# A change to a kernel

A Trainium2 kernel in Tile. Each change is traced through the code before it is run; then its result is given, and at the end why.

## The inputs

From the reference program:

~~~python
D_MODEL = 1024
BATCH = 1
SEQ = 1024
DEPTH = 1
DEC_BATCH = 1
DEC_SEQ = 64
PAST_LEN = 512
CHUNK = 64
Q_BLOCK = 128
NORM_EPS = 1e-6
SSM_D_INNER = 2 * D_MODEL
SSM_HEAD_DIM = 64
SSM_HEADS = SSM_D_INNER // SSM_HEAD_DIM
SSM_GROUPS = 4
SSM_HEADS_PER_GROUP = SSM_HEADS // SSM_GROUPS
SSM_D_STATE = 128
SSM_CONV = 4
SSM_CONV_DIM = SSM_D_INNER + 2 * SSM_GROUPS * SSM_D_STATE
DT_MIN = 1e-3
DT_MAX = 1e-1
ATT_HEADS = 8
ATT_HEAD_DIM = 64
ATT_QK_WIDTH = 2 * ATT_HEADS * ATT_HEAD_DIM
ATT_V_WIDTH = ATT_HEADS * 2 * ATT_HEAD_DIM
ROPE_THETA = 500000.0
ROT_DIM = ATT_HEAD_DIM // 4
D_FF = 2816
FFN_CONV = 3
IN_SIZES = (SSM_D_INNER, SSM_CONV_DIM, SSM_HEADS, ATT_QK_WIDTH, ATT_QK_WIDTH, ATT_V_WIDTH, D_MODEL, D_MODEL)
IN_WIDTH = sum(IN_SIZES)
kernel_name = "hybrid_ssd_diffattn_convffn_stream_step"
~~~

The reference program's inputs, by name, type and shape:

~~~text
x_prompt: float32 [1, 1024, 1024]
x_sample: float32 [1, 64, 1024]
cache_k: float32 [1, 1, 512, 16, 64]
cache_v: float32 [1, 1, 512, 8, 128]
state_ssm: float32 [1, 1, 32, 64, 128]
state_ssm_conv: float32 [1, 1, 3, 3072]
state_ffn_conv: float32 [1, 1, 2, 2816]
norm_mix_w: float32 [1, 1024]
w_in: float32 [1, 1024, 10272]
ssm_conv_w: float32 [1, 4, 3072]
ssm_conv_b: float32 [1, 3072]
ssm_dt_bias: float32 [1, 32]
ssm_a_log: float32 [1, 32]
ssm_d: float32 [1, 32]
ssm_norm_w: float32 [1, 2048]
q_norm_w: float32 [1, 64]
k_norm_w: float32 [1, 64]
lambda_q1: float32 [1, 64]
lambda_k1: float32 [1, 64]
lambda_q2: float32 [1, 64]
lambda_k2: float32 [1, 64]
subln_w: float32 [1, 128]
w_branch_ssm: float32 [1, 2048, 1024]
w_branch_attn: float32 [1, 1024, 1024]
w_out: float32 [1, 1024, 1024]
norm_ffn_w: float32 [1, 1024]
w_up: float32 [1, 1024, 5632]
ffn_conv_w: float32 [1, 3, 2816]
ffn_conv_b: float32 [1, 2816]
w_down: float32 [1, 2816, 1024]
~~~

## The kernel

This version passes the check below. Parts that the changes do not touch are left out, as marked.

~~~python
import math
from itertools import chain
from contextlib import ExitStack
import concourse.bass as bass
import concourse.tile as tile
from concourse import mybir
from concourse._compat import with_exitstack
F32 = mybir.dt.float32
R32 = mybir.dt.float32r
AF = mybir.ActivationFunctionType
ALU = mybir.AluOpType
AX = mybir.AxisListType
PSUM = bass.MemoryType.PSUM
DRAM = bass.MemoryType.DRAM
P = 128
D = 1024
KT = D // P
TP, TS = 1024, 64
T = TP + TS
PAST = 512
WIDE = ((0, 384), (384, 384), (768, 320))
EPS = 1e-6
LAMBDA_INIT = 0.8 - 0.6 * math.exp(0.0)
NEG = -1.0e30
DFF = 2816
FT = DFF // P
HALF = T // 2
NORM = (128, 256, 256, 256, 192)
LN_EXP = "natural_log_exp_and_others"
DOWN = (4, 4, 4, 4, 3, 3)
FPADW = 2 + TP + 2 + TS
FCONVW = FPADW - 2
CONV_TILES = 24
B_Q, B_K, B_V, B_Z, B_X, B_G = 0, 8, 16, 20, 36, 60
WMAX = 4 * (256 + 16)
ATT_ORDER = (7, 0, 6, 1, 5, 2, 8, 4, 3)
BG = 4
LAG = 2
QR = 10
QSQ = 1
BF = 3
GATE_AT = 2
UPB = 5
NXR = 4
NSQ = 3
QUICK = 400
AT = 4
AHEAD_IN = 100
AHEAD = 100
ZR = 3
ATT_STEPS = 1.9
SCAN_STEPS = 2.5
SPLIT = 5
BRANCH_AT = 9
def group(g):
    return 16 + g, 20 + g, *range(4 * g, 4 * g + 4)
ORDER = (("z", range(4)), ("c", group(0)), ("g", range(15, -1, -1)), ("c", group(1)), ("c", group(2)),
         ("z", range(4, 8)), ("c", group(3)), ("z", range(8, 16)))
O_MIX, O_FFN, O_CW, O_CB, O_SN, O_D = 0, 8, 16, 112, 136, 152
O_QN, O_KN, O_FW, O_FB, O_CS = 168, 176, 184, 250, 272
O_FS, O_DTB, O_AL, O_SUB, O_LAM = 344, 388, 420, 452, 580
N_PRM = 836
@with_exitstack
def hybrid_layer(ctx: ExitStack, tc: tile.TileContext, xT, prm, cst, rope, wvd, win, wbs, wba, wout, wup, wdn,
                 ckT, cv, st0, yT, kT, v, ssm, conv, ffn):
    nc = tc.nc
    V, S, G, PE = nc.vector, nc.scalar, nc.gpsimd, nc.tensor
    act = S.activation
    load = nc.sync.dma_start
    dram = ctx.enter_context(tc.tile_pool(name="dram", bufs=1, space=DRAM))
    cp = ctx.enter_context(tc.tile_pool(name="cp", bufs=1))
    def scratch(name, shape, dt=F32):
        return dram.tile(shape, dt, name=name, tag=name)
# ... lines 74 to 81 left out
    par = cp.tile([P, N_PRM], F32, name="par")
    con = cp.tile([P, 4 * P], F32, name="con")
    ident, ones, tri, blk = (con[:, i * P : (i + 1) * P] for i in range(4))
    eps_t = cp.tile([P, 1], F32, name="eps_t")
    V.memset(eps_t, EPS)
    def col(o):
        return par[:, o : o + 1]
    pm = ctx.enter_context(tc.tile_pool(name="pm", bufs=2, space=PSUM))
    more, at_bank = None, 0
    def acc(w):
        nonlocal at_bank
        at_bank = (at_bank + 1) % 5
        pool, tag = (more, "mx") if more is not None and at_bank < 3 else (pm, "mm")
        t = pool.tile([P, 512], F32, name=tag, tag=tag)
        return t[:, :w]
    wp = tc.alloc_tile_pool(name="wp", bufs=1, side="right")
    xn_pool = tc.alloc_tile_pool(name="xn", bufs=1, side="right")
    xn_hi = xn_pool.tile([P, KT, T], R32, name="xn_hi")
    xn_lo = xn_pool.tile([P, KT, T], R32, name="xn_lo")
    extra, turn, ahead, quick = None, 0, AHEAD_IN, QUICK
    def weights(block, k, m, pool=None):
        nonlocal turn
        if pool is None:
            turn = (turn + 1) % 3
        p, b = (pool, 1) if pool is not None else (extra, 1) if extra is not None and turn == 0 else (wp, 2)
        w = p.tile([P, WMAX], F32, name="w_f", tag="w_f", bufs=b)
        hi = p.tile([P, WMAX], R32, name="w_hi", tag="w_hi", bufs=b)
        lo = p.tile([P, WMAX], R32, name="w_lo", tag="w_lo", bufs=b)
        w, hi, lo = (t[:, : k * m].rearrange("p (k m) -> p k m", k=k) for t in (w, hi, lo))
        with tc.high_priority(ahead):
            load(out=w, in_=block.rearrange("p (k m) -> p k m", k=k))
            S.copy(hi, w)
            V.tensor_tensor(out=lo, in0=w, in1=hi, op=ALU.subtract)
        return hi, lo
    def product(ps, terms):
        n = len(terms)
        for i, (a_hi, a_lo, b_hi, b_lo) in enumerate(terms):
            PE.matmul(ps, a_hi, b_hi, start=i == 0, stop=False)
            PE.matmul(ps, a_hi, b_lo, start=False, stop=False)
            PE.matmul(ps, a_lo, b_hi, start=False, stop=i == n - 1)
    def project(block, evac):
        w_hi, w_lo = weights(block, KT, P)
        for c, w in WIDE:
            ps = acc(w)
            product(ps, [(w_hi[:, k], w_lo[:, k], xn_hi[:, k, c : c + w], xn_lo[:, k, c : c + w]) for k in range(KT)])
            with tc.high_priority(quick or ahead):
                evac(ps, c, w)
            yield
    def branch(stage, pair, src, wts, g0, add, out):
        def octet():
            return [br.tile([P, 8, HALF], R32, name=n, tag=n, bufs=2) for n in ("b_hi", "b_lo")]
        def bring(c, k, hi, lo):
            if stage is None:
                for u, t in enumerate((hi, lo)):
                    load(out=t[:, k].bitcast(F32), in_=src[D * u + P * k : D * u + P * (k + 1), c : c + HALF])
                return
            for a in (0, HALF // 2):
                q = slice(a, a + HALF // 2)
                t = stage()
                load(out=t, in_=src[P * k : P * (k + 1), c + a : c + a + HALF // 2])
                S.copy(hi[:, k, q], t)
                V.tensor_tensor(out=lo[:, k, q], in0=t, in1=hi[:, k, q], op=ALU.subtract)
        parts = [octet(), None]
        for k in range(8):
            bring(0, k, *parts[0])
        for x, c in enumerate((0, HALF)):
            hi, lo = parts[x]
            if x == 0:
                parts[1] = octet()
            for m in range(KT):
                r = slice(P * m, P * (m + 1))
                two = pair()
                gt, at = two[:, :HALF], two[:, HALF:T]
                first = load(out=gt, in_=g_sc[g0 + P * m : g0 + P * (m + 1), c : c + HALF])
                if add is not None:
                    load(out=at, in_=add[r, c : c + HALF])
                w_hi, w_lo = weights(wts[m], KT, P)
                if x == 0 and m >= LAG:
                    with tc.issue_after(first.ins):
                        for k in range(8 * (m - LAG) // (8 - LAG), 8 * (m - LAG + 1) // (8 - LAG)):
                            bring(HALF, k, *parts[1])
                for a in (0, HALF // 2):
                    q = slice(a, a + HALF // 2)
                    ps = acc(HALF // 2)
                    product(ps, [(w_hi[:, k], w_lo[:, k], hi[:, k, q], lo[:, k, q]) for k in range(KT)])
                    with tc.high_priority(ahead):
                        V.scalar_tensor_tensor(gt[:, q], gt[:, q], 1.0, ps, ALU.add, ALU.mult)
                if add is not None:
                    V.tensor_tensor(out=gt, in0=gt, in1=at, op=ALU.add)
                out(m, c, gt)
                yield
    def store(dst):
        return lambda m, c, t: load(out=dst[P * m : P * (m + 1), c : c + HALF], in_=t)
    def run(gen):
        for _ in gen:
            pass
    def rstd_of(pool, out, mean, w, tag, scale=1.0, top=384):
        t = [pool.tile([P, top], F32, name=f"{tag}{i}", tag=f"{tag}{i}") for i in range(2)]
        u, r = (x[: out.shape[0], :w] for x in t)
        act(u, mean, AF.Ln, bias=eps_t[: out.shape[0]], scale=scale)
        act(r, u, AF.Exp, scale=-0.5)
        V.tensor_scalar(u, mean, -0.5 * scale, -0.5 * EPS, ALU.mult, ALU.add)
        V.tensor_tensor(out=u, in0=u, in1=r, op=ALU.mult)
        V.tensor_tensor(out=u, in0=u, in1=r, op=ALU.mult)
        V.scalar_tensor_tensor(out, u, 1.5, r, ALU.add, ALU.mult)
    dq = tc.alloc_tile_pool(name="dq", bufs=1)
    dt_tok, dtw, nacum, decs = (dq.tile([P, 9, 32], F32, name=n) for n in ("dt_tok", "dtw", "nacum", "decs"))
    conv_o = dq.tile([P, CONV_TILES, 6], F32, name="conv_o")
    s1 = ExitStack()
    ps1 = s1.enter_context(tc.tile_pool(name="ps1", bufs=1, space=PSUM))
    more = s1.enter_context(tc.tile_pool(name="psx", bufs=3, space=PSUM))
    def stat(w):
        t = ps1.tile([P, 512], F32, name="st", tag="st", bufs=3)
        return t[:, :w]
    st = tc.alloc_tile_pool(name="st", bufs=1, side="right")
    extra = tc.alloc_tile_pool(name="wx1", bufs=1, side="right")
    first = tc.alloc_tile_pool(name="wx0", bufs=1, side="right")
    with tc.tile_pool(name="nx", bufs=1) as nx:
        S.preload_act_table_set(LN_EXP)
        c = 0
        for x, w in enumerate(NORM):
            xc = nx.tile([P, KT, max(NORM)], F32, name="xc", tag="xc", bufs=3)
            ps = stat(w)
            for k in range(KT):
                load(out=xc[:, k, :w], in_=xT[:, k, c : c + w])
                if x == 0 and k == 3:
                    load(out=con, in_=cst)
            if x == 0:
                load(out=par, in_=prm)
            for k in range(KT):
                sq = nx.tile([P, max(NORM)], F32, name="nsq", tag="nsq", bufs=NSQ)
                if k % 2:
                    (G if x else V).tensor_tensor(out=sq[:, :w], in0=xc[:, k, :w], in1=xc[:, k, :w], op=ALU.mult)
                else:
                    act(sq[:, :w], xc[:, k, :w], AF.Square)
                PE.matmul(ps, ones, sq[:, :w], start=k == 0, stop=k == KT - 1)
            rs = nx.tile([P, max(NORM)], F32, name="nrs", tag="nrs", bufs=2)
            rstd_of(nx, rs[:, :w], ps, w, "nn", 1.0 / D, max(NORM))
            for k in range(KT):
                xr = nx.tile([P, max(NORM)], F32, name="nxr", tag="nxr", bufs=NXR)
                (G if k % 3 == 2 else V).tensor_tensor(out=xr[:, :w], in0=xc[:, k, :w], in1=rs[:, :w], op=ALU.mult)
                act(xn_hi[:, k, c : c + w], xr[:, :w], AF.Copy, scale=col(O_MIX + k))
                V.scalar_tensor_tensor(xn_lo[:, k, c : c + w], xr[:, :w], col(O_MIX + k), xn_hi[:, k, c : c + w], ALU.mult, ALU.subtract)
            c += w
    def staged(name):
        return st.tile([P, 384], F32, name=name, tag="zr", bufs=ZR)
    def values(f, dt=None, pools=(None, None)):
        m = 256 if dt is None else 272
        w2 = [weights(win[B_V + 2 * f - 4 + u] if dt is None else wvd[2 * f + u], 4, m, pools[u]) for u in range(2)]
        for i in range(9):
            n = min(P, T - i * P)
            ps = acc(m)[:n]
            product(ps, [(xn_hi[:, k, P * i : P * i + n], xn_lo[:, k, P * i : P * i + n],
                          w2[k // 4][0][:, k % 4], w2[k // 4][1][:, k % 4]) for k in range(KT)])
            vo = staged("vo")[:, :256]
            with tc.high_priority(quick or ahead):
                S.copy(vo[:n], ps[:, :256])
                if dt is not None:
                    V.tensor_tensor(out=dt[:n, i, 16 * f : 16 * f + 16], in0=ps[:, 256:],
                                    in1=par[:n, O_DTB + 16 * f : O_DTB + 16 * f + 16], op=ALU.add)
            load(out=v[P * i : P * i + n, 256 * f : 256 * (f + 1)], in_=vo[:n])
            yield
    V.memset(dtw[TS:, 8], 0.0)
    two = [values(0, dtw), values(1, dtw, (extra, first))]
    for _ in range(9):
        for u in two:
            next(u)
    quick = None
    first.release()
    with tc.tile_pool(name="qk", bufs=1) as qk:
        rp = qk.tile([P, 2, T], F32, name="rp")
        load(out=rp, in_=rope)
        wq8 = qk.tile([P, 8], F32, name="wq8")
        V.tensor_scalar_mul(wq8, par[:, O_QN : O_QN + 8], 0.125)
        def row(name, w=T):
            t = qk.tile([P, T], F32, name=name, tag="qr", bufs=QR)
            return t[:, :w]
        def split_out(src, j, n, to):
            hi = qk.tile([P, T], R32, name="qh", tag="qh", bufs=2)[:, :n]
            lo = qk.tile([P, T], R32, name="ql", tag="ql", bufs=2)[:, :n]
            S.copy(hi, src)
            V.tensor_tensor(out=lo, in0=src, in1=hi, op=ALU.subtract)
            for u, t in enumerate((hi, lo)):
                load(out=to[D * u + P * j : D * u + P * (j + 1), :], in_=t.bitcast(F32))
        def heads(blk0, wcol, to, plain):
            ss = row("ss")
            rows = [row("qr") for _ in range(KT)]
            def block(j):
                r = rows[j]
                def evac(ps, c, w):
                    S.copy(r[:, c : c + w], ps)
                    if j == 0:
                        act(ss[:, c : c + w], ps, AF.Square)
                    else:
                        sq = qk.tile([P, 384], F32, name="qsq", tag="qsq", bufs=QSQ)
                        act(sq[:, :w], ps, AF.Square)
                        V.tensor_tensor(out=ss[:, c : c + w], in0=ss[:, c : c + w], in1=sq[:, :w], op=ALU.add)
                return project(win[blk0 + j], evac)
            tiles = [block(j) for j in range(KT)]
            run(chain(*tiles))
            rs = qk.tile([P, T], F32, name="qrs", tag="qrs")
            for c, w in WIDE:
                ps = stat(w)
                PE.matmul(ps, blk, ss[:, c : c + w], start=True, stop=True)
                rstd_of(qk, rs[:, c : c + w], ps, w, "qn", 1.0 / 64)
            def finish(j):
                if plain is not None:
                    load(out=plain[P * j : P * (j + 1), :], in_=rows[j])
                split_out(rows[j], j, T, to)
            for j in range(2, KT):
                V.scalar_tensor_tensor(rows[j], rows[j], wcol(j), rs, ALU.mult, ALU.mult)
                finish(j)
            for j in range(2):
                V.scalar_tensor_tensor(rows[j], rows[j], wcol(j), rs, ALU.mult, ALU.mult)
            for c in (0, T // 2):
                cs = slice(c, c + T // 2)
                t1 = qk.tile([P, T // 2], F32, name="t1", tag="t1")
                t2 = qk.tile([P, T // 2], F32, name="t2", tag="t2")
                x1, x2, co, si = rows[0][:, cs], rows[1][:, cs], rp[:, 0, cs], rp[:, 1, cs]
                V.tensor_tensor(out=t1, in0=x2, in1=si, op=ALU.mult)
                V.tensor_tensor(out=t2, in0=x1, in1=si, op=ALU.mult)
                V.tensor_tensor(out=x1, in0=x1, in1=co, op=ALU.mult)
                V.tensor_tensor(out=x1, in0=x1, in1=t1, op=ALU.subtract)
                V.tensor_tensor(out=x2, in0=x2, in1=co, op=ALU.mult)
                V.tensor_tensor(out=x2, in0=x2, in1=t2, op=ALU.add)
            for j in range(2):
                finish(j)
        def steps():
            small = lambda n: qk.tile([P, 9, 32], F32, name=n, tag=n)
            da, e, t, t2 = (small(n) for n in ("da", "de", "dt", "dt2"))
            u = dtw
            act(e, u, AF.Abs)
            act(e, e, AF.Exp, scale=-1.0)
            V.tensor_scalar_add(t, e, 2.0)
            V.reciprocal(t, t)
            V.tensor_tensor(out=t, in0=t, in1=e, op=ALU.mult)
            V.tensor_tensor(out=t2, in0=t, in1=t, op=ALU.mult)
            V.tensor_scalar(e, t2, 1.0 / 17, None, ALU.mult)
            for n in (15, 13, 11, 9, 7, 5, 3):
                V.scalar_tensor_tensor(e, e, 1.0 / n, t2, ALU.add, ALU.mult)
            V.scalar_tensor_tensor(e, e, 1.0, t, ALU.add, ALU.mult)
            V.tensor_scalar_max(u, u, 0.0)
            V.scalar_tensor_tensor(dt_tok, e, 2.0, u, ALU.mult, ALU.add)
            an = qk.tile([P, 32], F32, name="an")
            act(an, par[:, O_AL : O_AL + 32], AF.Exp)
            V.scalar_tensor_tensor(da, dt_tok, -1.0, an.unsqueeze(1).to_broadcast([P, 9, 32]), ALU.mult, ALU.mult)
            V.memset(da[TS:, 8, :], 0.0)
            flat = lambda x: x.rearrange("p a b -> p (a b)")
            pa = stat(288)
            PE.matmul(pa, tri, flat(da), start=True, stop=True)
            V.tensor_scalar(flat(nacum), pa, -1.0, None, ALU.mult)
            pl = stat(288)
            PE.matmul(pl, ones, flat(da), start=True, stop=True)
            act(flat(decs), pl, AF.Exp)
            V.tensor_tensor(out=flat(dtw), in0=pl, in1=flat(nacum), op=ALU.add)
            act(dtw, dtw, AF.Exp)
            V.tensor_tensor(out=dtw, in0=dtw, in1=dt_tok, op=ALU.mult)
            af, ef = row("af")[:32], row("ef")[:32]
            for c, w in WIDE:
                pf = stat(512)
                for i in range(c // P, -(-(c + w) // P)):
                    n = min(P, T - i * P)
                    PE.matmul(pf[:32, i * P - c : i * P - c + n], da[:n, i], tri[:n, :n], start=True, stop=True)
                V.tensor_copy(af[:, c : c + w], pf[:32, :w])
                act(ef[:, c : c + w], pf[:32, :w], AF.Exp)
            load(out=a_sc, in_=af)
            load(out=e_sc, in_=ef)
        steps()
        heads(B_Q, lambda j: wq8[:, j : j + 1], q_st, None)
        run(values(2))
        run(values(3))
        for j in range(KT):
            ck = row("ck", PAST)
            load(out=ck, in_=ckT[P * j : P * (j + 1), :])
            split_out(ck, j, PAST, c_st)
        heads(B_K, lambda j: col(O_KN + j), k_st, kT)
    s1.close()
    more = None
    ahead = AHEAD
    extra.release()
    extra = None
    cv_pool = tc.alloc_tile_pool(name="cv", bufs=1, side="right")
    def gate_tiles(tiles):
        for j in tiles:
            def evac(ps, c, w):
                gt = staged("gt")[:, :w]
                act(gt, ps, AF.Tanh, scale=0.5)
                load(out=g_sc[P * j : P * (j + 1), c : c + w], in_=gt)
            yield from project(win[B_G + j], evac)
    def z_tiles(tiles):
        for j in tiles:
            def evac(ps, c, w):
                zr = staged("zr")[:, :w]
                S.copy(zr, ps)
                load(out=z_sc[P * j : P * (j + 1), c : c + w], in_=zr)
            yield from project(win[B_Z + j], evac)
    def conv_tiles(tiles):
        for f in tiles:
            tail = None
            def evac(ps, c, w):
                nonlocal tail
                n = min(w, TP - c)
                pre = cv_pool.tile([P, 387], F32, name="pre", tag="pre", bufs=2)
                cc = cv_pool.tile([P, 384], F32, name="cc", tag="cc", bufs=3)
                if tail is None:
                    G.memset(pre[:, 0:3], 0.0)
                else:
                    G.tensor_copy(pre[:, 0:3], tail)
                S.copy(pre[:, 3 : 3 + n], ps[:, :n])
                tail, m = pre[:, n : n + 3], w
                if n < w:
                    m = w + 3
                    G.tensor_copy(pre[:, n + 3 : n + 6], par[:, O_CS + 3 * f : O_CS + 3 * f + 3])
                    S.copy(pre[:, n + 6 : w + 6], ps[:, n:])
                    G.tensor_copy(conv_o[:, f, 0:3], tail)
                    G.tensor_copy(conv_o[:, f, 3:6], pre[:, w + 3 : w + 6])
                cw = lambda i: col(O_CW + 4 * f + i)
                act(cc[:, :m], pre[:, :m], AF.Identity, bias=col(O_CB + f), scale=cw(0))
                for i in range(1, 4):
                    V.scalar_tensor_tensor(cc[:, :m], pre[:, i : i + m], cw(i), cc[:, :m], ALU.mult, ALU.add)
                load(out=x_sc[P * f : P * (f + 1), c : c + n], in_=cc[:, :n])
                if n < w:
                    load(out=x_sc[P * f : P * (f + 1), c + n : c + w], in_=cc[:, n + 3 : m])
            yield from project(win[B_X + f], evac)
    def stream():
        for kind, which in ORDER:
            yield from {"c": conv_tiles, "z": z_tiles, "g": gate_tiles}[kind](which)
    filler, spare = stream(), 0.0
    def fill(rate):
        nonlocal spare
        spare += rate
        while spare >= 1:
            next(filler, None)
            spare -= 1
    with tc.tile_pool(name="at", bufs=1) as at, tc.tile_pool(name="psa", bufs=1, space=PSUM) as pa:
        lam = at.tile([P, 4], F32, name="lam")
        lt = at.tile([P, 512], F32, name="lt", tag="a_t", bufs=AT)[:, :64]
        wsub = at.tile([P, P], F32, name="wsub")
        V.tensor_scalar_mul(wsub, par[:, O_SUB : O_SUB + P], 1.0 - LAMBDA_INIT)
        for i in range(2):
            a = O_LAM + 128 * i
            V.tensor_tensor(out=lt, in0=par[:, a : a + 64], in1=par[:, a + 64 : a + 128], op=ALU.mult)
            V.reduce_sum(lam[:, i : i + 1], lt, axis=AX.X)
            act(lam[:, i : i + 1], lam[:, i : i + 1], AF.Exp)
        nlam = at.tile([P, 1], F32, name="nlam")
        V.tensor_tensor(out=nlam, in0=lam[:, 1:2], in1=lam[:, 0:1], op=ALU.subtract)
        V.tensor_scalar_add(nlam, nlam, -LAMBDA_INIT)
        def head_tiles(h):
            def fetch(name, n, b, parts):
                t = at.tile([P, n], R32, name=name, tag=name, bufs=b)
                for lo, src in parts:
                    load(out=t[lo : lo + src.shape[0]].bitcast(F32), in_=src)
                return t
            by_head = lambda d: [d.rearrange("(x h) t -> h x t", h=16)[2 * h + c] for c in range(2)]
            q, k, ck = by_head(q_st), by_head(k_st), by_head(c_st)
# ... lines 437 to 441 left out
            v_t = at.tile([P, 9, P], F32, name="v_t", tag="v_t", bufs=2)
            load(out=v_t[:, :8], in_=v[0:TP, P * h : P * (h + 1)].rearrange("(a p) e -> p a e", p=P))
            load(out=v_t[:TS, 8], in_=v[TP:T, P * h : P * (h + 1)])
            cv_t = at.tile([P, 4, P], F32, name="cv_t", tag="cv_t", bufs=1)
            load(out=cv_t, in_=cv[:, P * h : P * (h + 1)].rearrange("(a p) e -> p a e", p=P))
            return q_t, kh_t, kl_t, ch_t, cl_t, v_t, cv_t
        def attend(h, i, tiles, o_t, ssq, s0):
            q_t, kh_t, kl_t, ch_t, cl_t, v_t, cv_t = tiles
            n = min(P, T - i * P)
            nk = P * (i + 1) if i < 8 else PAST + TS
            sm = at.tile([P, 2], F32, name="sm", tag="sm", bufs=3)
            mx = at.tile([P, 2], F32, name="mx", tag="mx", bufs=3)
            both = None
            sc = []
            for c in range(2):
                if nk <= 512:
                    if both is None:
                        both = pa.tile([P, 1024], F32, name="sc", tag="sc", bufs=2)
                    ps = both[:, 512 * c : 512 * c + 512]
                else:
                    ps = pa.tile([P, 1024], F32, name="sc", tag="sc", bufs=2)
                sc.append(ps)
                for a in range(0, nk, 512):
                    b = min(512, nk - a)
                    if i < 8:
                        r_hi, r_lo = kh_t[c][:, a : a + b], kl_t[c][:, a : a + b]
                    elif a == 0:
                        r_hi, r_lo = ch_t[c], cl_t[c]
                    else:
                        r_hi, r_lo = kh_t[c][:, TP:T], kl_t[c][:, TP:T]
                    lhs = q_t[c][:, P * i : P * i + n]
                    PE.matmul(ps[:n, a : a + b], lhs, r_hi, start=True, stop=False)
                    PE.matmul(ps[:n, a : a + b], lhs, r_lo, start=False, stop=True)
                if both is None:
                    if i < 8:
                        V.memset(ps[0:64, nk - 64 : nk], NEG)
                    V.tensor_reduce(out=mx[:n, c : c + 1], in_=ps[:n, :nk], axis=AX.X, op=ALU.max, negate=True)
            if both is not None:
                b3 = both.rearrange("p (c k) -> p c k", c=2)
                V.memset(b3[0:64, :, nk - 64 : nk], NEG)
                V.tensor_reduce(out=mx[:n], in_=b3[:n, :, :nk], axis=AX.X, op=ALU.max, negate=True)
            pr = []
            for c in range(2):
                p_t = at.tile([P, 1024], F32, name="p_t", tag="p_t", bufs=4)
                dst = s0[:n, i : i + 1] if c == 0 else sm[:n, 0:1]
                act(p_t[:n, :nk], sc[c][:n, :nk], AF.Exp, bias=mx[:n, c : c + 1], accum_out=dst)
                pr.append(p_t)
            V.reciprocal(sm[:n, 1:2], sm[:n, 0:1])
            V.scalar_tensor_tensor(sm[:n, 1:2], sm[:n, 1:2], nlam[:n], s0[:n, i : i + 1], ALU.mult, ALU.mult)
            V.scalar_tensor_tensor(pr[1][:n, :nk], pr[1][:n, :nk], sm[:n, 1:2], pr[0][:n, :nk], ALU.mult, ALU.add)
            yield
            a_t = []
            nb = -(-nk // P)
            for b0 in range(0, nb, 4):
                pt = pa.tile([P, 512], F32, name="pt", tag="pt", bufs=2)
                a4 = at.tile([P, 512], F32, name="a_t", tag="a_t", bufs=AT)
                a_t.append(a4)
                full = 0
                for b in range(b0, min(nb, b0 + 4)):
                    kw = min(P, nk - b * P)
                    PE.transpose(pt[:kw, (b - b0) * P : (b - b0) * P + n], pr[1][:n, b * P : b * P + kw], ident[:n, :n])
                    full += kw == P
                m3 = lambda x, k: x.rearrange("p (a b) -> p a b", b=P)[:, :k, :n]
                if full:
                    if (i + b0 // 4) % 2:
                        S.copy(m3(a4, full), m3(pt, full))
                    else:
                        V.tensor_copy(m3(a4, full), m3(pt, full))
                else:
                    V.tensor_copy(a4[:TS, :n], pt[:TS, :n])
            po = pa.tile([P, 512], F32, name="po", tag="pt", bufs=2)
            for b in range(nb):
                kw = min(P, nk - b * P)
                if i < 8:
                    rhs = v_t[:, b]
                elif b < 4:
                    rhs = cv_t[:, b]
                else:
                    rhs = v_t[:TS, 8]
                PE.matmul(po[:n, :P], a_t[b // 4][:kw, b % 4 * P : b % 4 * P + n], rhs, start=b == 0, stop=b == nb - 1)
            S.copy(o_t[:n, i], po[:n, :P])
            act(po[:n, P : 2 * P], po[:n, :P], AF.Square, accum_out=ssq[:n, i : i + 1])
            yield
        def head_out(h, o_t, ssq, s0):
            ms, rs, t0, t1 = (at.tile([P, 9], F32, name=n, tag=n, bufs=2) for n in ("ms", "ors", "on0", "on1"))
            V.tensor_tensor(out=ms, in0=s0, in1=s0, op=ALU.mult)
            V.tensor_scalar(ms, ms, EPS * 128, None, ALU.mult)
            V.tensor_tensor(out=ms, in0=ms, in1=ssq, op=ALU.add)
            act(t0, ms, AF.Ln, scale=1.0 / 128)
            act(t0, t0, AF.Exp, scale=-0.5)
            V.tensor_scalar(ms, ms, -0.5 / 128, None, ALU.mult)
            V.tensor_tensor(out=ms, in0=ms, in1=t0, op=ALU.mult)
            V.tensor_tensor(out=t1, in0=ms, in1=t0, op=ALU.mult)
            V.scalar_tensor_tensor(rs, t1, 1.5, t0, ALU.add, ALU.mult)
            for b0 in range(0, 9, 4):
                pt = pa.tile([P, 512], F32, name="pt2", tag="pt", bufs=2)
                top = min(9, b0 + 4)
                for i in range(b0, top):
                    n = min(P, T - i * P)
                    V.scalar_tensor_tensor(o_t[:n, i], o_t[:n, i], rs[:n, i : i + 1], wsub[:n], ALU.mult, ALU.mult)
                    PE.transpose(pt[:, (i - b0) * P : (i - b0) * P + n], o_t[:n, i], ident[:n, :n])
                w = min(T, top * P) - b0 * P
                hi, lo = (at.tile([P, 512], R32, name=n, tag="a_t", bufs=AT)[:, :w] for n in ("oh", "ol"))
                S.copy(hi, pt[:, :w])
                V.tensor_tensor(out=lo, in0=pt[:, :w], in1=hi, op=ALU.subtract)
                for u, t in enumerate((hi, lo)):
                    load(out=o_sc[D * u + P * h : D * u + P * (h + 1), b0 * P : b0 * P + w], in_=t.bitcast(F32))
        late = []
        for h in range(8):
            tiles = head_tiles(h)
            o_t = at.tile([P, 9, P], F32, name="o_t", tag="o_t", bufs=2)
            ssq = at.tile([P, 9], F32, name="ssq", tag="ssq", bufs=2)
            s0 = at.tile([P, 9], F32, name="s0", tag="s0", bufs=2)
            V.memset(ssq, 1.0)
            V.memset(s0, 1.0)
            last = None
            for x, i in enumerate(ATT_ORDER):
                unit = attend(h, i, tiles, o_t, ssq, s0)
                next(unit)
                if last is not None:
                    run(last)
                last = unit
                for f in late:
                    f()
                late = []
                fill(ATT_STEPS)
            run(last)
            late = [lambda h=h, o=o_t, q=ssq, s=s0: head_out(h, o, q, s)]
        late[0]()
    with tc.tile_pool(name="sp", bufs=1) as sp, tc.tile_pool(name="pss", bufs=1, space=PSUM) as pss:
        def fetch(g, c, w):
            t = sp.tile([P, 10, 384], F32, name="in", tag="in", bufs=2)
            four = slice(4 * P * g, 4 * P * (g + 1))
            for u in range(2):
                load(out=t[:, u, :w], in_=x_sc[P * (16 + 4 * u + g) : P * (17 + 4 * u + g), c : c + w])
            for u, d in ((2, x_sc), (6, z_sc)):
                load(out=t[:, u : u + 4, :w], in_=d[four, c : c + w].rearrange("(j p) t -> p j t", p=P))
            return t
        def gate(t, w, after=None):
            with tc.issue_after(after.ins) if after is not None else ExitStack():
                for u in range(0, 10, SPLIT):
                    last = act(t[:, u : u + SPLIT, :w], t[:, u : u + SPLIT, :w], AF.Silu)
            with tc.issue_after(last.ins):
                S.preload_act_table_set(LN_EXP)
            return t[:, 0:2], t[:, 2:6], t[:, 6:10, :w]
        def step(g, ch, o, bx, xs, y, state):
            L = P if ch < 8 else TS
            c0, cs = P * ch, slice(o, o + L)
            h8 = slice(8 * g, 8 * g + 8)
            bc = sp.tile([P, 8, P], F32, name="bc", tag="bc", bufs=3)
            load(out=bc[:, :, :L], in_=a_sc[h8, c0 : c0 + L].unsqueeze(0).to_broadcast([P, 8, L]))
            e2 = sp.tile([P, 4, P], F32, name="e2", tag="e2", bufs=2)
# ... lines 594 to 597 left out
            tr = pss.tile([P, 512], F32, name="tr", tag="tr")
            for j in range(4):
                PE.transpose(tr[:L, P * j : P * (j + 1)], xs[:, j, cs], ident)
            cb = pss.tile([P, 512], F32, name="cb", tag="cb")
            PE.transpose(cb[:L, 0:P], bx[:, 0, cs], ident)
            PE.matmul(cb[:L, P : P + L], bx[:, 0, cs], bx[:, 1, cs], start=True, stop=True)
            b_cb = sp.tile([P, 2 * P], F32, name="b_cb", tag="b_cb", bufs=2)
            S.copy(b_cb[:L, : P + L], cb[:L, : P + L])
            xdt = sp.tile([P, 8, 64], F32, name="xdt", tag="xdt", bufs=2)
            xw = sp.tile([P, 8, 64], F32, name="xw", tag="xw", bufs=2)
# ... lines 608 to 614 left out
            yi = pss.tile([P, 4, P], F32, name="yi", tag="yi")
# ... lines 616 to 618 left out
            if ch == 8:
                state = sp.tile([P, 512], F32, name="state", tag="state", bufs=2)
                load(out=state, in_=st0[:, 512 * g : 512 * (g + 1)])
            if state is not None:
                ye = pss.tile([P, 4, P], F32, name="ye", tag="ye")
# ... lines 624 to 629 left out
            up = pss.tile([P, 512], F32, name="stp", tag="stp")
            PE.matmul(up, b_cb[:L, :P], xw[:L].rearrange("p e q -> p (e q)"), start=True, stop=True)
            new = sp.tile([P, 512], F32, name="state", tag="state", bufs=2)
# ... lines 633 to 641 left out
        def gated(g, c, w, xs, zt, y):
# ... lines 643 to 650 left out
            ps = pss.tile([P, 512], F32, name="gst", tag="gst")[:, :w]
            PE.matmul(ps, ones, zt[:, 0], start=True, stop=True)
            rs = sp.tile([P, 384], F32, name="grs", tag="grs", bufs=2)[:, :w]
# ... lines 654 to 657 left out
        def scan():
# ... lines 659 to 661 left out
            for i, (g, c, w) in enumerate(spans):
# ... lines 663 to 667 left out
                y = sp.tile([P, 4, 384], F32, name="y", tag="y", bufs=2)
# ... lines 669 to 675 left out
        def stage():
            return bs.tile([P, HALF // 2], F32, name="b_f", tag="b_f", bufs=BF)
        def pair():
            return bs.tile([P, T], F32, name="b_g", tag="b_g", bufs=BG)
        def branch_tiles():
            nonlocal br, bs
            cv_pool.release()
            st.release()
            xn_pool.release()
            br = tc.alloc_tile_pool(name="br", bufs=1, side="right")
            bs = tc.alloc_tile_pool(name="bs", bufs=1, side="right")
            yield from branch(None, pair, o_sc, wba, D, None, store(m_sc))
            yield from branch(stage, pair, y_sc[:D], wbs[0], 0, m_sc, store(n_sc))
# ... lines 689 to 693 left out
        load(out=conv, in_=conv_o)
        run(filler)
    dq.release()
    mix_pool = tc.alloc_tile_pool(name="mixp", bufs=1)
    mix = [mix_pool.tile([P, KT, T], R32, name=f"mix{i}") for i in range(2)]
    def mixed(m, c, t):
        q = slice(c, c + HALF)
        S.copy(mix[0][:, m, q], t)
        V.tensor_tensor(out=mix[1][:, m, q], in0=t, in1=mix[0][:, m, q], op=ALU.subtract)
# ... lines 703 to 705 left out
    x2_pool = tc.alloc_tile_pool(name="x2", bufs=1, side="right")
    x2_hi = x2_pool.tile([P, KT, T], R32, name="x2_hi")
    x2_lo = x2_pool.tile([P, KT, T], R32, name="x2_lo")
    psf = ctx.enter_context(tc.tile_pool(name="psf", bufs=1, space=PSUM))
    with tc.tile_pool(name="op", bufs=1) as op:
        for c, w in WIDE:
            cs = slice(c, c + w)
            x1 = []
            s1_t = op.tile([P, 384], F32, name="s1", tag="s1")[:, :w]
            for m in range(KT):
                x = op.tile([P, 384], F32, name="x1", tag="x1", bufs=11)[:, :w]
# ... lines 717 to 725 left out
                else:
                    sq = op.tile([P, 384], F32, name="sq", tag="sq", bufs=2)[:, :w]
                    act(sq, x, AF.Square)
                    G.tensor_tensor(out=s1_t, in0=s1_t, in1=sq, op=ALU.add)
            ps = psf.tile([P, 512], F32, name="st2", tag="st2")[:, :w]
            PE.matmul(ps, ones, s1_t, start=True, stop=True)
            rs = op.tile([P, 384], F32, name="rs", tag="rs")[:, :w]
            rstd_of(op, rs, ps, w, "n2", 1.0 / D)
            for k in range(KT):
                xr = op.tile([P, 384], F32, name="xr", tag="xr", bufs=2)[:, :w]
# ... lines 736 to 739 left out
    extra = tc.alloc_tile_pool(name="wx2", bufs=1)
    with tc.tile_pool(name="fq", bufs=1) as fq, tc.tile_pool(name="fp", bufs=1) as fp:
        ffn_o = fq.tile([P, FT, 4], F32, name="ffn_o")
        xa = fp.tile([P, KT, T], F32, name="xa")
        for m in range(KT):
            load(out=xa[:, m], in_=x1_sc[P * m : P * (m + 1), :])
        def up(block):
            w_hi, w_lo = weights(block, KT, P)
            for c, w in WIDE:
                ps = psf.tile([P, 512], F32, name="up", tag="up", bufs=UPB)[:, :w]
                product(ps, [(w_hi[:, k], w_lo[:, k], x2_hi[:, k, c : c + w], x2_lo[:, k, c : c + w]) for k in range(KT)])
                yield ps, c, w
        def hidden(f):
            pre = fq.tile([P, FPADW], F32, name="fpre", tag="fpre")
# ... lines 754 to 762 left out
            cc = fq.tile([P, FCONVW], F32, name="fcc", tag="fcc", bufs=2)
# ... lines 764 to 768 left out
            hi = fp.tile([P, T], R32, name="f_hi", tag="f_hi", bufs=5)
            lo = fp.tile([P, T], R32, name="f_lo", tag="f_lo", bufs=5)
# ... lines 771 to 797 left out
        load(out=ffn, in_=ffn_o)
# ... lines 799 to 801 left out
def pack(inputs):
    import numpy as np
    A = {k: np.asarray(a) for k, a in inputs.items()}
    def blocks(w, m=P):
        k, n = w.shape
        return np.ascontiguousarray(w.reshape(k // P, P, n // m, m).transpose(2, 1, 0, 3).reshape(n // m, P, -1))
    def rows(v):
        return v.reshape(-1, P).T
# ... lines 810 to 827 left out
    prm = np.concatenate([
        rows(A["norm_mix_w"][0]), rows(A["norm_ffn_w"][0]),
        A["ssm_conv_w"][0].reshape(4, 24, P).transpose(2, 1, 0).reshape(P, 96), rows(A["ssm_conv_b"][0]),
        rows(A["ssm_norm_w"][0]), rows(np.repeat(A["ssm_d"][0], 64)),
        hd(A["q_norm_w"][0]), hd(A["k_norm_w"][0]),
        A["ffn_conv_w"][0].reshape(3, FT, P).transpose(2, 1, 0).reshape(P, 3 * FT), rows(A["ffn_conv_b"][0]),
# ... lines 834 to 839 left out
    cst = np.concatenate([np.eye(P), np.ones((P, P)), i[:, None] <= i[None, :], (i[:, None] % 16) == (i[None, :] % 16)], 1)
# ... lines 841 to 855 left out
_OUTS = [((D, T), "float32"), ((D, T), "float32"), ((T, D), "float32"), ((2, P, 2 * D), "float32"),
         ((P, CONV_TILES, 6), "float32"), ((P, FT, 4), "float32")]
def unpack(got):
    import numpy as np
    yT, kT, v, ssm, conv, ffn = got
# ... lines 861 to 870 left out
def kernel(**inputs):
# ... lines 872 to 877 left out
    arrays, args = {}, []
    for name, a in pack(inputs).items():
        arrays[f"in_{name}_dram"] = a
        args.append(nc.dram_tensor(f"in_{name}_dram", a.shape, _mybir.dt.from_np(a.dtype), kind="ExternalInput").ap())
    for i, (shape, dtype) in enumerate(_OUTS):
        dt = _mybir.dt.from_np(_np.dtype(dtype))
        args.append(nc.dram_tensor(f"out_{i}_dram", shape, dt, kind="ExternalOutput").ap())
# ... lines 885 to 889 left out
~~~

## The check

Each version is built for the chip and then run in the instruction-level simulator with its race detector on. The run must end, and the outputs must be finite and agree with the reference within bounds. A version can fail by a data race, a semaphore race, a deadlock, NaN or inf, wrong values, a read of memory that it has not written, or a refusal by the build. The simulator fills memory that was never written with NaN and refuses most reads of bytes that still belong to an earlier tile. Tile gives a tile its slot at its first write; tiles of one tag take their slots in the order in which the code first writes them, while other ready work may be reordered; a deadlock over slots is found when the kernel is built.

## Change 1, to the kernel above

~~~diff
--- before.py
+++ after.py
@@ -1,5 +1,5 @@
 import math
-from itertools import chain
+from itertools import accumulate, chain
 from contextlib import ExitStack
 import concourse.bass as bass
 import concourse.tile as tile
@@ -196,38 +196,13 @@
     st = tc.alloc_tile_pool(name="st", bufs=1, side="right")
     extra = tc.alloc_tile_pool(name="wx1", bufs=1, side="right")
     first = tc.alloc_tile_pool(name="wx0", bufs=1, side="right")
-    with tc.tile_pool(name="nx", bufs=1) as nx:
-        S.preload_act_table_set(LN_EXP)
-        c = 0
-        for x, w in enumerate(NORM):
-            xc = nx.tile([P, KT, max(NORM)], F32, name="xc", tag="xc", bufs=3)
-            ps = stat(w)
-            for k in range(KT):
-                load(out=xc[:, k, :w], in_=xT[:, k, c : c + w])
-                if x == 0 and k == 3:
-                    load(out=con, in_=cst)
-            if x == 0:
-                load(out=par, in_=prm)
-            for k in range(KT):
-                sq = nx.tile([P, max(NORM)], F32, name="nsq", tag="nsq", bufs=NSQ)
-                if k % 2:
-                    (G if x else V).tensor_tensor(out=sq[:, :w], in0=xc[:, k, :w], in1=xc[:, k, :w], op=ALU.mult)
-                else:
-                    act(sq[:, :w], xc[:, k, :w], AF.Square)
-                PE.matmul(ps, ones, sq[:, :w], start=k == 0, stop=k == KT - 1)
-            rs = nx.tile([P, max(NORM)], F32, name="nrs", tag="nrs", bufs=2)
-            rstd_of(nx, rs[:, :w], ps, w, "nn", 1.0 / D, max(NORM))
-            for k in range(KT):
-                xr = nx.tile([P, max(NORM)], F32, name="nxr", tag="nxr", bufs=NXR)
-                (G if k % 3 == 2 else V).tensor_tensor(out=xr[:, :w], in0=xc[:, k, :w], in1=rs[:, :w], op=ALU.mult)
-                act(xn_hi[:, k, c : c + w], xr[:, :w], AF.Copy, scale=col(O_MIX + k))
-                V.scalar_tensor_tensor(xn_lo[:, k, c : c + w], xr[:, :w], col(O_MIX + k), xn_hi[:, k, c : c + w], ALU.mult, ALU.subtract)
-            c += w
     def staged(name):
         return st.tile([P, 384], F32, name=name, tag="zr", bufs=ZR)
-    def values(f, dt=None, pools=(None, None)):
+    def values(f, dt=None, pools=(None, None), rtok=None):
         m = 256 if dt is None else 272
         w2 = [weights(win[B_V + 2 * f - 4 + u] if dt is None else wvd[2 * f + u], 4, m, pools[u]) for u in range(2)]
+        if dt is not None:
+            yield
         for i in range(9):
             n = min(P, T - i * P)
             ps = acc(m)[:n]
@@ -235,17 +210,69 @@
                           w2[k // 4][0][:, k % 4], w2[k // 4][1][:, k % 4]) for k in range(KT)])
             vo = staged("vo")[:, :256]
             with tc.high_priority(quick or ahead):
-                S.copy(vo[:n], ps[:, :256])
-                if dt is not None:
-                    V.tensor_tensor(out=dt[:n, i, 16 * f : 16 * f + 16], in0=ps[:, 256:],
-                                    in1=par[:n, O_DTB + 16 * f : O_DTB + 16 * f + 16], op=ALU.add)
+                if dt is None:
+                    S.copy(vo[:n], ps[:, :256])
+                else:
+                    act(vo[:n], ps[:, :256], AF.Copy, scale=rtok[:n, i : i + 1])
+                    V.scalar_tensor_tensor(dt[:n, i, 16 * f : 16 * f + 16], ps[:, 256:], rtok[:n, i : i + 1],
+                                           par[:n, O_DTB + 16 * f : O_DTB + 16 * f + 16], ALU.mult, ALU.add)
             load(out=v[P * i : P * i + n, 256 * f : 256 * (f + 1)], in_=vo[:n])
             yield
-    V.memset(dtw[TS:, 8], 0.0)
-    two = [values(0, dtw), values(1, dtw, (extra, first))]
-    for _ in range(9):
-        for u in two:
-            next(u)
+    with tc.tile_pool(name="nx", bufs=1) as nx:
+        S.preload_act_table_set(LN_EXP)
+        xs = nx.tile([P, KT, T], F32, name="xs")
+        rs_all = nx.tile([P, T], F32, name="rs_all")
+        rtok = dq.tile([P, 9], F32, name="rtok")
+        spans = list(zip(accumulate(NORM, initial=0), NORM))
+        def bring_x(c, w):
+            for k in (0, 4):
+                load(out=xs[:, k : k + 4, c : c + w], in_=xT[:, k : k + 4, c : c + w])
+        def scaled(c, w):
+            cs = slice(c, c + w)
+            for k in range(KT):
+                act(xn_hi[:, k, cs], xs[:, k, cs], AF.Copy, scale=col(O_MIX + k))
+                V.scalar_tensor_tensor(xn_lo[:, k, cs], xs[:, k, cs], col(O_MIX + k), xn_hi[:, k, cs], ALU.mult, ALU.subtract)
+            ps = stat(w)
+            for k in range(KT):
+                sq = nx.tile([P, max(NORM)], F32, name="nsq", tag="nsq", bufs=NSQ)[:, :w]
+                act(sq, xs[:, k, cs], AF.Square)
+                PE.matmul(ps, ones, sq, start=k == 0, stop=k == KT - 1)
+            rstd_of(nx, rs_all[:, cs], ps, w, "nn", 1.0 / D, max(NORM))
+        def by_token(c, w):
+            for o in range(0, w, P):
+                n, a = min(P, w - o), (c + o) // P
+                ps = stat(1)
+                PE.matmul(ps[:n], rs_all[:, c + o : c + o + n], ident[:, 0:1], start=True, stop=True)
+                V.tensor_copy(rtok[:n, a : a + 1], ps[:n])
+        def normed(c, w):
+            cs = slice(c, c + w)
+            for k in range(KT):
+                x = xs[:, k, cs]
+                V.tensor_tensor(out=x, in0=x, in1=rs_all[:, cs], op=ALU.mult)
+                act(xn_hi[:, k, cs], x, AF.Copy, scale=col(O_MIX + k))
+                V.scalar_tensor_tensor(xn_lo[:, k, cs], x, col(O_MIX + k), xn_hi[:, k, cs], ALU.mult, ALU.subtract)
+        V.memset(dtw[TS:, 8], 0.0)
+        bring_x(*spans[0])
+        load(out=par[:, :16], in_=prm[:, :16])
+        two = [values(0, dtw, rtok=rtok), values(1, dtw, (extra, first), rtok)]
+        next(two[0])
+        load(out=con, in_=cst)
+        bring_x(*spans[1])
+        next(two[1])
+        load(out=par[:, 16:], in_=prm[:, 16:])
+        for c, w in spans[2:]:
+            bring_x(c, w)
+        scaled(*spans[0])
+        for x, (c, w) in enumerate(spans):
+            if x + 1 < len(spans):
+                scaled(*spans[x + 1])
+            for _ in range(-(-w // P)):
+                for u in two:
+                    next(u)
+            by_token(c, w)
+            if x:
+                normed(*spans[x - 1])
+        normed(*spans[-1])
     quick = None
     first.release()
     with tc.tile_pool(name="qk", bufs=1) as qk:
~~~

### Trace

1. The diff, hunk by hunk.
 - Import: `accumulate` is added to `chain`.
 - The old `nx` block is removed. It held tags `xc`, `nsq`, `nrs`, `nn0/1` and `nxr`, and loaded `con` and `par`.
 - `values` gains `rtok` and an extra `yield` after `weights` when `dt is not None`. Its evacuation now scales by `rtok[:n, i : i + 1]`.
 - The new `nx` block has `xs` [128,8,1088], `rs_all` [128,1088], `nsq` with 3 buffers, `nn0/1`, and `rtok` [128,9] in `dq`.
 - New helpers are `bring_x`, `scaled`, `by_token` and `normed`. `stat` (tag `st`, 3 PSUM banks) is also used with width 1.
 - The loads of `par` are split at column 16, and a new driver loop steps the two generators.

2. Spans. `accumulate(NORM, initial=0)` gives 0, 128, 384, 640, 896, 1088. Zipped with five widths this gives (0,128), (128,256), (384,256), (640,256), (896,192). The trips `-(-w // P)` are 1, 2, 2, 2, 2, which is nine, matching `range(9)` in `values`. The priming `next` stops at the new yield, so nine more calls reach i = 8 and its yield without exhausting the generator. Token tile i = 0 lies in span 0, 1 and 2 in span 1, 7 and 8 in span 4, where tile 8 has n = 64. The counts agree.

3. Space. Per partition the new `nx` is 34816 + 4352 + 3072 + 2048 = 44288 bytes, against 35840 before. Beside it stand `xn` 69632, `wp` 26112, the two extra weight pools 26112, `st` 4608, `dq` about 5250 and `cp` about 5440, so about 181400 in all. The Trainium skill (SBUF) gives about 208 KiB usable.
 A tighter place is the `qk` block, since `rtok` stays in `dq`. There `qk` holds 43520 + 8704 + 17408 + 4352 + 1536 + 4352 + 4608 + 3072 + 128 + 32 = 87712. The right side is 69632 + 26112 + 4608 + 13056 = 113408. `dq` is 4608 + 576 + 64 = 5248 and `cp` is 3360 + 2048 + 32 = 5440. The sum is 211808, leaving about 1,000 bytes, with `rtok` costing at most 64. Lines 74 to 81 are left out, so the total rests on the printed tiles; these fit.

4. Constants. `scaled` uses `col(O_MIX + k)`, columns 0 to 7, written by `load(out=par[:, :16], ...)` earlier in the code. `par[:n, O_DTB + ...]` reads columns 388 upward, written by `load(out=par[:, 16:], ...)` before the first evacuation is traced. `ones` and `ident` come from `con`, loaded before `scaled(*spans[0])`. All are written before their reads.

5. `scaled` on span 0. It reads `xs[:, k, 0:128]`, written by two loads of four k each. It writes both `xn` halves unnormalised, squares into `sq`, sums in one `st` bank over eight matmuls, and `rstd_of` writes `rs_all[:, 0:128]`. The `nsq` ring of three has each square consumed by its matmul at once, so no cycle forms. The accumulation starts at k == 0 and stops at k == 7 in its own tile.

6. `by_token`. The matmul takes `rs_all[:, c+o : c+o+n]` as stationary (128 by n) and `ident[:, 0:1]` as moving, giving [n,1] with row t equal to `rs_all[0, t]`. Because `ones` sums over all partitions, every row of `rs_all` holds the same value, so this is the token's rstd. Both operands are F32 in SBUF, the output is PSUM partitions 0 to n-1, and `V.tensor_copy` puts it in SBUF. Indices a = 0; 1, 2; ...; 7, 8 are right; for a = 8 only 64 rows are written, and only `[:64]` would be read. The operands are legal.

7. Who writes `rtok` before its first read? The readers are `act(vo[:n], ps[:, :256], AF.Copy, scale=rtok[:n, i : i + 1])` and the `V.scalar_tensor_tensor(dt[...], ps[:, 256:], rtok[:n, i : i + 1], ...)`. The only writer printed is `V.tensor_copy(rtok[:n, a : a + 1], ps[:n])` in `by_token`, and `rtok` is created inside this block, so no left-out line before it can write it. The driver's trip x = 0 runs by hand:
 - `scaled(*spans[1])` is traced; it touches no `rtok`.
 - `for u in two: next(u)` runs tile i = 0 of both generators. Each traces its product and then its evacuation, reading `rtok[:128, 0:1]`.
 - Only then comes `by_token(0, 128)`, which writes column 0.
 So the read of column 0 is traced before any write of it.

8. Does a later trip repair the order? Trip x = 1 traces tiles 1 and 2, reading columns 1 and 2, before `by_token(128, 256)` writes them. Trip x = 4 reads columns 7 and 8 before `by_token(896, 192)`. Each column is written once, after both its reads. No `memset` of `rtok` exists.

9. Could the scheduler move the write ahead of the read? Dependencies follow the traced order: with the read traced first, the later copy becomes a write after a read and must wait for the evacuation. `tc.high_priority(quick or ahead)` moves the evacuation earlier, not later. The order is therefore enforced the wrong way, and no race is left between the two. The first evacuation meets bytes of `rtok` that nobody wrote, on every schedule. No slot has been given either, since that comes at the first write.

10. `normed`. On trip x it follows the values of span x-1, traced in the previous trip, so those products read the unnormalised halves first, and the rewrite is ordered after them. The in-place `x` multiply is elementwise over the same access pattern with `rs_all` beside it. `normed(*spans[-1])` closes span 4. After the loop `xn` is normalised in all five spans for the `qk` block.

11. PSUM and weights. `stat` rotates three banks as before. `values(1, ...)` takes `extra` and `first`; `first.release()` comes after the loop. The one remaining yield of each generator is never taken, and nothing follows it.

12. Weighing. Shapes, counts, printed space and the rewrite of `xn` hold. The one certain fault is the read of `rtok` before any write, met at token tile 0 on every schedule. NaN in `v` and `dt` would be its consequence if the read were allowed; the read itself comes first. A refusal at build of a read from a tile without a slot is the other possible appearance. The forecast is a read of memory never written.

Verdict before the run: it reads memory that it has not written, or goes out of bounds (chance of passing: 3 in 100).

### Result

The version read memory that it had not written, or went out of bounds.

~~~text
RuntimeError: Attempt to read data for sbuf tensor rtok_117 (id: 18) accessed memory that's uninitialized
~~~

## Trying a fix

Step 7 found this fault, and step 8 extends it to every column. The uninitialized SBUF tensor `rtok_117` in the message is `rtok`; its id 18 names no column. The repair must trace `by_token(c, w)` before the inner loop of `next(u)` in every span.

~~~diff
--- before.py
+++ after.py
@@ -267,8 +267,8 @@
             if x + 1 < len(spans):
                 scaled(*spans[x + 1])
+            by_token(c, w)
             for _ in range(-(-w // P)):
                 for u in two:
                     next(u)
-            by_token(c, w)
             if x:
                 normed(*spans[x - 1])
~~~

Before span x's evacuations, `scaled` has written its `rs_all`, and `by_token` now writes columns 0; 1, 2; up to 7, 8. Tile 8 needs and gets only 64 rows. No tile is added, so space is unchanged. The `st` ring still holds short-lived tiles. What remains is a fault hidden behind the early stop, such as wrong values after `normed` or in the later reuse of `xn`; the traced orders make that unlikely. Chance of passing: 88 in 100.

The patched version passed the check.

The run confirms the order fault and the patch, though it was not run on a chip. It cures the fault. "The repair must trace `by_token(c, w)` before the inner loop" is too strong: only the evacuations read `rtok`. The patch gives up tracing a span's products ahead of the `by_token` matmuls. Splitting each product from its evacuation inside `values`, with the call between, would keep that.

## Why change 1 failed

The rule comes from the code and the message: a scale tile must be written, in traced order, before the evacuation that reads it. Before the change no evacuation read a scale: the `nx` block had put normalised values into `xn_hi` and `xn_lo` before `values` was traced, and `S.copy(vo[:n], ps[:, :256])` needed only the product.

A chip would be harmed (not run): unwritten bytes would scale `v` and enter `dtw`.

The trace in hindsight. Steps 7 to 9 decided it, and they hold.

One side remark is false. Step 11: "The one remaining yield of each generator is never taken"; each has 1 + 9 = 10 yields, and one priming call plus nine calls reach all ten. It does not touch the cause.

The space sums, 181400 rounded and 211808 with about 1,000 bytes left, recount correctly on the printed tiles; step 3 says that left-out lines 74 to 81 are not counted. The result settles step 12's doubt about a refusal at build: the read was stopped as an access to uninitialized data. The patched version passed, so no second fault lay behind it in this check.

To carry over. When a scale is moved from the operand to the evacuation, find the line that writes each column of the scale tile and check that it is traced before the evacuation that reads it, stepping generators by hand through the first trip.
